# A change to a kernel

A Trainium2 kernel in Tile for eight cores. Each change is traced through the code before it is run; then its result is given, and at the end why.

## The inputs

From the reference program:

~~~python
D_MODEL = 1024
BATCH = 1
SEQ = 1024
DEPTH = 1
D_MIX = D_MODEL
DIL_HEAD_DIM = 64
DIL_HEADS = (D_MIX // 2) // DIL_HEAD_DIM
DIL_WIDTH = DIL_HEADS * DIL_HEAD_DIM
DIL_BRANCHES = ((128, 1), (512, 4), (2048, 16))
MLA_NOPE = 128
MLA_ROPE = 64
MLA_QK_DIM = MLA_NOPE + MLA_ROPE
MLA_V_DIM = 128
MLA_HEADS = (D_MIX - DIL_WIDTH) // MLA_V_DIM
MLA_WIDTH = MLA_HEADS * MLA_V_DIM
MLA_Q_RANK = 256
MLA_KV_RANK = 128
ROPE_BASE = 10000.0
REL_BUCKETS = 32
REL_MAX_DIST = 2048
D_FF = 2816
FFN_RESID = 0.5
Q_BLOCK = 128
EPS = 1e-6
IN_COLS = 3 * DIL_WIDTH + MLA_Q_RANK + MLA_KV_RANK + MLA_ROPE
kernel_name = "hymba_dilated_mla_macaron"
_drawn_inputs = setup_float32
def setup_float32(seed: int = 0) -> dict:
    key = jax.random.key(0)
    ks = jax.random.split(key, 24)
    f32 = jnp.float32
    def w(k, shape, fan_in):
        return jax.random.normal(k, (DEPTH,) + shape, f32) * fan_in ** -0.5
    def g(k, dim):
        return 1.0 + 0.02 * jax.random.normal(k, (DEPTH, dim), f32)
    return {
        "x": jax.random.normal(ks[0], (BATCH, SEQ, D_MODEL), f32),
        "ffn1_norm": g(ks[1], D_MODEL),
        "ffn1_w_gate": w(ks[2], (D_MODEL, D_FF), D_MODEL),
        "ffn1_w_up": w(ks[3], (D_MODEL, D_FF), D_MODEL),
        "ffn1_w_down": w(ks[4], (D_FF, D_MODEL), D_FF),
        "mix_norm": g(ks[5], D_MODEL),
        "w_in": w(ks[6], (D_MODEL, IN_COLS), D_MODEL),
        "dil_q_norm": g(ks[7], DIL_HEAD_DIM),
        "dil_k_norm": g(ks[8], DIL_HEAD_DIM),
        "rel_bias": 0.2 * jax.random.normal(ks[9], (DIL_HEADS, REL_BUCKETS), f32),
        "mla_q_a_norm": g(ks[10], MLA_Q_RANK),
        "mla_w_q_b": w(ks[11], (MLA_Q_RANK, MLA_HEADS * MLA_QK_DIM), MLA_Q_RANK),
        "mla_kv_a_norm": g(ks[12], MLA_KV_RANK),
        "mla_w_kv_b": w(ks[13], (MLA_KV_RANK, MLA_HEADS * (MLA_NOPE + MLA_V_DIM)), MLA_KV_RANK),
        "mla_q_norm": g(ks[14], MLA_QK_DIM),
        "mla_k_norm": g(ks[15], MLA_QK_DIM),
        "out_norm_dil": g(ks[16], DIL_WIDTH),
        "out_norm_mla": g(ks[17], MLA_WIDTH),
        "w_out": w(ks[18], (D_MIX, D_MODEL), D_MIX),
        "ffn2_norm": g(ks[19], D_MODEL),
        "ffn2_w_gate": w(ks[20], (D_MODEL, D_FF), D_MODEL),
        "ffn2_w_up": w(ks[21], (D_MODEL, D_FF), D_MODEL),
        "ffn2_w_down": w(ks[22], (D_FF, D_MODEL), D_FF),
    }
def setup_float32(seed=0):
    import zlib
    import numpy as np
    out = dict(_drawn_inputs(seed))
    spreads = {}
    factors = {'ffn1_norm': 4.865,
     'dil_q_norm': 5.832,
     'dil_k_norm': 6.389,
     'mla_q_a_norm': 5.551,
     'mla_kv_a_norm': 3.82,
     'mla_q_norm': 6.075,
     'mla_k_norm': 6.414,
     'out_norm_dil': 107.705,
     'out_norm_mla': 113.059,
     'ffn2_norm': 27.362,
     'rel_bias': 3.199}
    for name, (base, spread) in spreads.items():
        noise = np.random.default_rng([zlib.crc32(name.encode()), seed]).standard_normal(out[name].shape)
        drawn = base * np.exp(spread * noise) if base else spread * noise
        out[name] = __import__('jax').numpy.asarray(drawn.astype(out[name].dtype))
    for name, factor in factors.items():
        out[name] = (out[name] * factor).astype(out[name].dtype)
    return out
def setup_inputs():
    return {k: jnp.asarray(v).astype(jnp.bfloat16) for k, v in setup_float32(0).items()}
~~~

## The kernel

This version passes the check below. Parts that the changes do not touch are left out, as marked.

~~~python
import math
import ml_dtypes
import numpy as np
from concourse import bass, mybir
BF = mybir.dt.bfloat16
F16 = mybir.dt.float16
F32 = mybir.dt.float32
AF = mybir.ActivationFunctionType
ALU = mybir.AluOpType
AX = mybir.AxisListType
EPS = 1e-6
NEG = -30000.0
G = [list(range(8))]
def input_shard_spec():
    return {
        "x": (None, "core_a", None),
        "ffn1_w_gate": (None, None, ("core_b", "hbm")),
        "ffn1_w_up": (None, None, ("core_b", "hbm")),
        "ffn1_w_down": (None, ("core_b", "hbm"), None),
        "rel_bias": (("core_a", "core_b", "hbm"), None),
    }
def _bucket(dist):
    max_exact = 16
    d = np.maximum(dist, 1).astype(np.float32)
    large = max_exact + (np.log(d / max_exact) / np.log(2048 / max_exact) * 16).astype(np.int32)
    large = np.minimum(large, 31)
    return np.where(dist < max_exact, dist, large).astype(np.int32)
def _tables():
    i = np.arange(1152)
    d = 1023 - i
    dc = np.maximum(d, 0)
    mult = (dc <= 128).astype(int) + ((dc % 4 == 0) & (dc <= 512)) + (dc % 16 == 0)
# ... lines 33 to 42 left out
        pos = 128 * b2 + 16 * s + 8 * j + u8
# ... lines 44 to 47 left out
        pos = (128 * (p // 16) + 16 * c + p % 16).astype(np.float32)
# ... lines 49 to 54 left out
    jsel = np.zeros((64, 2, 128), np.float32)
# ... lines 56 to 59 left out
def kernel(tc, ins, outs):
    nc = tc.nc
    out = outs[0]
    PE, V, S, P, SY = nc.tensor, nc.vector, nc.scalar, nc.gpsimd, nc.sync
# ... lines 64 to 72 left out
    def after(ins, on, sync=False):
        tc.add_manual_dep(ins.ins, on.ins.name, mybir.DependencyInfo(mybir.DependencyClass.Sync if sync else mybir.DependencyClass.NoSync, mybir.DependencyReason.DATA))
        return ins
    last_tab = [None]
    def tab(ins):
        if last_tab[0] is not None:
            after(ins, last_tab[0])
        last_tab[0] = ins
        return ins
    from contextlib import ExitStack
    with ExitStack() as st:
        cst = st.enter_context(tc.sbuf_pool(name="cst", bufs=1))
        wk = st.enter_context(tc.sbuf_pool(name="wk", bufs=2))
        big = st.enter_context(tc.sbuf_pool(name="big", bufs=1))
        dram = st.enter_context(tc.tile_pool(name="dram", bufs=1, space=bass.MemoryType.DRAM))
        def bt(shape, off, name, dt=BF):
            return big.tile(shape, dt, name=name, offset=off)
        HF = F16
# ... lines 91 to 103 left out
        w_out = bt([128, 8, 1024], 0, "w_out")
# ... lines 105 to 108 left out
        identb = cst.tile([128, 128], BF, name="identb")
        SY.dma_start(out=xh[:, 0, :], in_=xr[:, 0])
        SY.dma_start(out=identb[:], in_=c_id[:, :])
        for b in range(1, 4):
            SY.dma_start(out=xh[:, b, :], in_=xr[:, b])
        nrm1 = cst.tile([8, 128], BF, name="nrm1")
        S.dma_start(out=nrm1[:], in_=ins["ffn1_norm"][0:1, :].rearrange("o (k p) -> (o k) p", p=128))
        tab(S.preload_act_table_set("natural_log_exp_and_others"))
        epsT = cst.tile([128, 1], F32, name="epsT")
        V.memset(epsT[:], EPS)
        nrm = cst.tile([32, 128], BF, name="nrm")
# ... lines 120 to 122 left out
        for lo, hi in ((0, 256), (256, 512), (512, 640)):
            SY.dma_start(out=wg[:, :, lo:hi], in_=wgd[:, :, lo:hi])
            SY.dma_start(out=wu[:, :, lo:hi], in_=wud[:, :, lo:hi])
        SY.dma_start(out=wl[:, :, 0:64], in_=wgd[:, :, 640:704])
        SY.dma_start(out=wl[:, :, 64:128], in_=wud[:, :, 640:704])
        def rows(name, r0, k, w=128, lo=0):
            SY.dma_start(out=nrm[r0:r0 + k, 0:w], in_=ins[name][0:1, lo:lo + k * w].rearrange("o (k p) -> (o k) p", p=w))
        rows("mix_norm", 0, 8)
# ... lines 131 to 139 left out
        rb = cst.tile([34, 1], BF, name="rb")
        P.memset(rb[:], 1.0)
        SY.dma_start(out=rb[0:32, :], in_=ins["rel_bias"][:, :].rearrange("o n -> n o"))
        oh = bt([34, 1152], 0, "oh", F16)
        SY.dma_start(out=oh[:], in_=c_oh[:, :])
        wdd = ins["ffn1_w_down"][0]
        SY.dma_start(out=wd[:, 0:5, :], in_=wdd[0:640, :].rearrange("(k p) f -> p k f", p=128))
        SY.dma_start(out=wd[64:128, 5, :], in_=wdd[640:704, :])
        P.memset(wd[0:64, 5, :], 0.0)
        P.memset(h1[0:64, 5, :], 0.0)
        esel = cst.tile([128, 4, 128], HF, name="esel")
        SY.dma_start(out=esel[:], in_=c_esel[:, :, :])
        jsel = cst.tile([64, 2, 128], F32, name="jsel")
        SY.dma_start(out=jsel[:], in_=c_jsel[:, :, :])
        nhalf = cst.tile([128, 1], F32, name="nhalf")
        P.memset(nhalf[:], -0.5)
        maskt = cst.tile([128, 256], HF, name="maskt")
        SY.dma_start(out=maskt[:], in_=c_mask[bass.ds(pid & 1, 1), :, :].rearrange("o p f -> (o p) f"))
        rope = cst.tile([128, 64], F32, name="rope")
        SY.dma_start(out=rope[:], in_=c_rope[bass.ds(pid, 1), :, :].rearrange("o p f -> (o p) f"))
        rg = cst.tile([128, 2, 64], BF, name="rg")
        SY.dma_start(out=rg[:, 0, :], in_=ins["mla_q_norm"][0:1, 128:192].partition_broadcast(128))
        SY.dma_start(out=rg[:, 1, :], in_=ins["mla_k_norm"][0:1, 128:192].partition_broadcast(128))
        wid = ins["w_in"][0].rearrange("(k p) f -> p k f", p=128)
        for lo, hi in ((1536, 1984), (0, 512), (512, 1024), (1024, 1536)):
            SY.dma_start(out=w_in[:, :, lo:hi], in_=wid[:, :, lo:hi])
        SY.dma_start(out=w_qb[:], in_=ins["mla_w_q_b"][0].rearrange("(k p) f -> p k f", p=128))
        SY.dma_start(out=w_kvb[:], in_=ins["mla_w_kv_b"][0])
# ... lines 168 to 170 left out
        CH = [(0, 512), (512, 512), (1024, 512), (1536, 512), (2048, 512), (2560, 256)]
        offs = [53248, 69632, 86016, 102400, 118784, 135168]
        g2, u2w = {}, {}
        last_pre, gate_on = [None], [None]
        def pre(ins):
            if last_pre[0] is not None:
                after(ins, last_pre[0])
            if gate_on[0] is not None:
                after(ins, gate_on[0], True)
            last_pre[0] = ins
        def load_g(i):
            lo, n = CH[i]
            g2[i] = bt([128, 8, n], offs[i], f"g2_{i}")
            pre(SY.dma_start(out=g2[i][:], in_=g2d[:, :, lo:lo + n]))
        def load_u(i):
            lo, n = CH[i]
            u2w[i] = bt([128, 8, n], offs[i] + 16 * n, f"u2_{i}")
            pre(SY.dma_start(out=u2w[i][:], in_=u2d[:, :, lo:lo + n]))
        wd2k = {}
        def load_d(i, off, n=4):
            a = bt([128, n, 1024], off, f"wd2_{i}")
            pre(SY.dma_start(out=a[:], in_=d2d[:, 4 * i:4 * i + n, :]))
            for k in range(n):
                wd2k[4 * i + k] = a[:, k, :]
        load_g(0)
        def rsq(dst, src, dim, bias):
            tab(S.activation(out=dst, in_=src, func=AF.Ln, scale=1.0 / dim, bias=bias))
            tab(S.activation(out=dst, in_=dst, func=AF.Exp, scale=-0.5))
        ident = cst.tile([128, 128], F16, name="ident")
        gT1 = cst.tile([128, 8], F32, name="gT1")
        gT = cst.tile([128, 32], F32, name="gT")
        ps = tc.psum_pool(name="ps1", bufs=1, reuse_waits="tile")
        with ps as pp:
            V.tensor_copy(ident[:], identb[:])
            gps = pp.tile([128, 8], BF, name="gps", tag="tp", bufs=2)
            PE.transpose(gps[:], nrm1[:], identb[0:8, 0:8])
            V.tensor_copy(gT1[:], gps[:])
            rx = cst.tile([128, 4], F32, name="rx")
            sx = cst.tile([128, 4], F32, name="sx")
            xn, tps = [], []
            def nrm_x(b):
                if b % 2 == 0:
                    junk = wk.tile([128, 1024], BF, name="junk", bufs=1)
                    S.activation(out=junk[:], in_=xh[:, b, :], func=AF.Square, accum_out=sx[:, b:b + 1])
                else:
                    junk2 = wk.tile([128, 1024], BF, name="junk2", bufs=1)
# ... lines 217 to 220 left out
                tp = pp.tile([128, 8, 128], HF, name="tp", tag="tp", bufs=2)
                for k in range(8):
                    PE.transpose(tp[:, k, :], t[:, 128 * k:128 * (k + 1)], ident[:])
                tps.append(tp)
            def ev_x(b):
                tp, bs = tps[b], slice(128 * b, 128 * (b + 1))
                nv = 5
                V.tensor_tensor(out=xT[:, 0:nv, bs], in0=tp[:, 0:nv], in1=gT1[:, 0:nv].unsqueeze(2).to_broadcast([128, nv, 128]), op=ALU.mult)
                for k in range(nv, 8):
                    S.activation(out=xT[:, k, bs], in_=tp[:, k], func=AF.Copy, scale=gT1[:, k:k + 1])
            nrm_x(0); nrm_x(1); ev_x(0); ev_x(1)
            pgu = [[pp.tile([128, 512], F32, name="pg", tag="A", bufs=4) for _ in range(2)] for _ in range(2)]
            def gu_half(m, h):
                for w, t in ((wg, pgu[m][0]), (wu, pgu[m][1])):
                    for k in range(8):
                        PE.matmul(t[:, 256 * h:256 * (h + 1)], w[:, k, 128 * m:128 * (m + 1)], xT[:, k, 256 * h:256 * (h + 1)], start=k == 0, stop=k == 7)
# ... lines 237 to 242 left out
            def prep_a():
                gps = pp.tile([128, 32], BF, name="gps", tag="tp", bufs=2)
                PE.transpose(gps[:], nrm[:], identb[0:32, 0:32])
                V.tensor_copy(gT[:], gps[:])
                gd = cst.tile([64, 1], F32, name="gd")
                V.scalar_tensor_tensor(out=gd[:], in0=gT[0:64, 27:28], scalar=-0.125, in1=gT[0:64, 28:29], op0=ALU.mult, op1=ALU.mult)
                gn = cst.tile([128, 1], F32, name="gn")
                V.scalar_tensor_tensor(out=gn[:], in0=gT[:, 29:30], scalar=192 ** -0.5, in1=gT[:, 30:31], op0=ALU.mult, op1=ALU.mult)
                return gd, gn
            tb = cst.tile([128, 1024], F16, name="tb")
            def prep_tb():
                rbb = wk.tile([34, 128], BF, name="rbb", bufs=1)
                V.tensor_copy(rbb[:], rb[:].to_broadcast([34, 128]))
                gdr = dram.tile([128, 1152], F16, name="gdr")
                grow = bt([128, 1152], 4096, "grow", F16)
                for c in range(3):
                    cs = slice(384 * c, 384 * (c + 1))
                    pb = pp.tile([128, 384], F32, name="pb", tag="B", bufs=2)
# ... lines 261 to 265 left out
            rt = cst.tile([128, 2, 2, 64], F32, name="rt")
            def prep_rope():
                cosb, sinb = rope[:, 0:32], rope[:, 32:64]
                for i, sc in ((0, 192 ** -0.5), (1, 1.0)):
                    V.scalar_tensor_tensor(out=rt[:, i, 0, 0:32], in0=rg[:, i, 0:32], scalar=sc, in1=cosb, op0=ALU.mult, op1=ALU.mult)
                    V.scalar_tensor_tensor(out=rt[:, i, 0, 32:64], in0=rg[:, i, 32:64], scalar=sc, in1=cosb, op0=ALU.mult, op1=ALU.mult)
                    V.scalar_tensor_tensor(out=rt[:, i, 1, 0:32], in0=rg[:, i, 32:64], scalar=-sc, in1=sinb, op0=ALU.mult, op1=ALU.mult)
                    V.scalar_tensor_tensor(out=rt[:, i, 1, 32:64], in0=rg[:, i, 0:32], scalar=sc, in1=sinb, op0=ALU.mult, op1=ALU.mult)
            for m in range(5):
                if m < 2:
                    pg, pu = pgu[m]
                else:
                    pg = pp.tile([128, 512], F32, name="pg", tag="A", bufs=4)
                    pu = pp.tile([128, 512], F32, name="pu", tag="A", bufs=4)
# ... lines 280 to 282 left out
                sg = wk.tile([128, 512], HF, name="sg")
# ... lines 284 to 290 left out
            pg = pp.tile([128, 512], F32, name="pg", tag="A", bufs=4)
            for k in range(8):
                PE.matmul(pg[:], wl[:, k, :], xT[:, k, :], start=k == 0, stop=k == 7)
            sg = wk.tile([128, 512], HF, name="sg")
# ... lines 295 to 298 left out
            CP = [(0, 512), (512, 256), (768, 256)]
            x1 = cst.tile([128, 1024], F32, name="x1")
            with tc.collective(replica_groups=G, shared_outs=[r_[:] for r_ in rcv], sems=3) as cc:
                for c, (lo, w) in enumerate(CP):
                    cs = slice(lo, lo + w)
                    for b in range(4):
                        pd = pp.tile([128, 512], F32, name="pd", tag="B", bufs=2)
# ... lines 306 to 308 left out
                    inc = cc.remote_dma_broadcast_einops(rcv[c][:], snd[c][:], remote_sem=cc.sems[c], rearrange="R (S u) b f -> S (R u) b f", sizes={"u": 16})
                    cc.wait_inc(cc.sems[c], inc, acquire=[rcv[c][:]])
            hT = cst.tile([128, 8, 128], HF, name="hT", tag="hT")
            ss1 = cst.tile([128, 2], F32, name="ss1")
            px = [None, None]
            hp = None
            for c, (lo, w) in enumerate(CP):
                if c < 2:
                    hp = pp.tile([128, 4, 128], F32, name="hp", tag="A", bufs=4)
                    px[c] = pp.tile([128, 512], F32, name="px", tag="B", bufs=2)
# ... lines 319 to 327 left out
                if c != 1:
                    i = min(c, 1)
                    junk = wk.tile([128, 1024], BF, name="junk", bufs=1)
# ... lines 331 to 334 left out
            E = cst.tile([128, 3], F32, name="E")
            eE = cst.tile([128, 3], F32, name="eE")
# ... lines 337 to 339 left out
            def proj(lo, n):
                t = pp.tile([128, 512], F32, name="pj", tag="A", bufs=4)
                for k in range(8):
                    PE.matmul(t[:, 0:n], hT[:, k, :], w_in[:, k, lo:lo + n], start=k == 0, stop=k == 7)
                return t
# ... lines 345 to 359 left out
            OT = bt([128, 8, 128], o, "OT", HF); o += 2048
            with tc.collective(replica_groups=G, shared_outs=[rD[:], vD[:], rB[:], q1[:], k1[:], vM[:]], sems=6) as cc:
                pm = proj(1536, 448)
                cn = wk.tile([128, 384], HF, name="cn", bufs=1)
                V.tensor_copy(cn[:], pm[:, 0:384])
                sl = wk.tile([128, 3], F32, name="sl")
                for i, (lo, hi) in enumerate(((0, 256), (256, 384), (384, 448))):
                    junk = wk.tile([128, 1024], BF, name="junk", bufs=1)
                    S.activation(out=junk[:, 0:hi - lo], in_=pm[:, lo:hi], func=AF.Square, accum_out=sl[:, i:i + 1])
                pe_k = wk.tile([128, 64], F32, name="pe_k", bufs=1)
                S.copy(pe_k[:], pm[:, 384:448])
                def dil_sq(t):
                    sq = wk.tile([128, 512], F32, name="dsq", bufs=1)
                    S.activation(out=sq[:], in_=t[:], func=AF.Square)
                    s8 = wk.tile([128, 8], F32, name="s8")
                    V.tensor_reduce(out=s8[:], in_=sq[:].rearrange("p (h c) -> p h c", h=8), axis=AX.X, op=ALU.add)
                    rsq(s8[:], s8[:], 64, eE[:, 0:1])
                    return s8
                def dil_norm(t, s8):
                    qn = wk.tile([128, 512], HF, name="qn", tag="qn")
                    V.tensor_tensor(out=qn[:].rearrange("p (h c) -> p h c", h=8), in0=t[:].rearrange("p (h c) -> p h c", h=8), in1=s8[:].unsqueeze(2).to_broadcast([128, 8, 64]), op=ALU.mult)
                    return qn
                def dil_tr(qn):
                    tq = pp.tile([64, 8, 128], HF, name="tp", tag="tp", bufs=2)
                    for hh in range(8):
                        PE.transpose(tq[:, hh, :], qn[:, 64 * hh:64 * (hh + 1)], ident[:])
                    return tq
                tpq = proj(0, 512)
                tp = pp.tile([128, 3, 128], HF, name="tp", tag="tp", bufs=2)
                for k in range(3):
                    PE.transpose(tp[:, k, :], cn[:, 128 * k:128 * (k + 1)], ident[:])
                cT = wk.tile([128, 3, 128], HF, name="cT", bufs=1)
# ... lines 392 to 396 left out
                R2 = cst.tile([128, 2], F32, name="R2")
                tab(S.activation(out=R2[:], in_=E[:, 0:2], func=AF.Ln))
                tab(S.activation(out=R2[:], in_=R2[:], func=AF.Exp, scale=-0.5))
                pq = [pp.tile([128, 384], F32, name="pq", tag="B", bufs=2) for _ in range(2)]
                pk = [pp.tile([128, 512], F32, name="pkv", tag="A", bufs=4) for _ in range(2)]
# ... lines 402 to 407 left out
                rho = cst.tile([128, 3], F32, name="rho")
# ... lines 409 to 413 left out
                u1 = wk.tile([128, 64], F32, name="u1", bufs=1)
                u2 = wk.tile([128, 64], F32, name="u2", bufs=1)
# ... lines 416 to 419 left out
                s4 = wk.tile([128, 4], F32, name="s4")
                for hh in range(4):
                    junk = wk.tile([128, 1024], BF, name="junk", bufs=1)
                    S.activation(out=junk[:, 0:192], in_=pq[hh // 2][:, 192 * (hh % 2):192 * (hh % 2) + 192], func=AF.Square, accum_out=s4[:, hh:hh + 1])
                rsq(s4[:], s4[:], 192, eE[:, 2:3])
                qf = wk.tile([128, 4, 192], HF, name="qf", bufs=1)
                t1 = wk.tile([128, 4, 64], F32, name="t1", bufs=1)
                t2 = wk.tile([128, 4, 64], F32, name="t2", bufs=1)
# ... lines 428 to 439 left out
                s4k = wk.tile([128, 4], F32, name="s4k")
                for hh in range(4):
                    junk = wk.tile([128, 1024], BF, name="junk", bufs=1)
# ... lines 443 to 453 left out
                inc = cc.remote_dma_broadcast_einops(rD[:], sD[:], remote_sem=cc.sems[0], rearrange="R p S f -> S p R f")
                cc.wait_inc(cc.sems[0], inc, acquire=[rD[:]])
                S.activation(out=sV[:].rearrange("p s f -> p (s f)"), in_=tv[:], func=AF.Copy, scale=R2[:, 0:1])
                inc = cc.remote_dma_broadcast_einops(vD[:], sV[:], remote_sem=cc.sems[1], rearrange="R (b u) S f -> S (R u) b f", sizes={"u": 16})
                cc.wait_inc(cc.sems[1], inc, acquire=[vD[:]])
                tq1 = pp.tile([128, 4, 128], HF, name="tp", tag="tp", bufs=2)
                for hh in range(4):
                    PE.transpose(tq1[:, hh, :], qf[:, hh, 0:128], ident[:])
                kf = wk.tile([128, 4, 192], HF, name="kf", bufs=1)
                rkp = wk.tile([128, 4], F32, name="rkp", bufs=1)
# ... lines 464 to 469 left out
                tq2 = pp.tile([64, 4, 128], HF, name="tp", tag="tp", bufs=2)
# ... lines 471 to 476 left out
                tk2 = pp.tile([64, 4, 128], HF, name="tp", tag="tp", bufs=2)
# ... lines 478 to 480 left out
                tk1 = pp.tile([128, 4, 128], HF, name="tp", tag="tp", bufs=2)
                for hh in range(4):
                    PE.transpose(tk1[:, hh, :], kf[:, hh, 0:128], ident[:])
                V.tensor_copy(sA[:, :, 64:192].rearrange("p (h j) f -> p h j f", j=2), tk1[:].unsqueeze(2).to_broadcast([128, 4, 2, 128]))
                for c in range(2):
                    kv = pk[c][:].rearrange("p (h c) -> p h c", h=2)
                    S.activation(out=sA[:, 4 * c:4 * c + 4, 192:320].rearrange("p (h j) f -> p h j f", j=2), in_=kv[:, :, 128:256].unsqueeze(2).to_broadcast([128, 2, 2, 128]), func=AF.Copy, scale=R2[:, 1:2])
                inc = cc.remote_dma_broadcast_einops(rB[:], sB[:], remote_sem=cc.sems[2], rearrange="R p S f -> S p R f")
                cc.wait_inc(cc.sems[2], inc, acquire=[rB[:]])
                inc = cc.remote_dma_broadcast_einops(q1[:], sA[:, :, 0:64], remote_sem=cc.sems[3], rearrange="R p S f -> S p R f")
                cc.wait_inc(cc.sems[3], inc, acquire=[q1[:]])
                inc = cc.remote_dma_broadcast_einops(k1[:], sA[:, :, 64:192], remote_sem=cc.sems[4], rearrange="R p S f -> S p R f")
                cc.wait_inc(cc.sems[4], inc, acquire=[k1[:]])
                inc = cc.remote_dma_broadcast_einops(vM[:], sA[:, :, 192:320], remote_sem=cc.sems[5], rearrange="R (b u) S f -> S (R u) b f", sizes={"u": 16})
                cc.wait_inc(cc.sems[5], inc, acquire=[vM[:]])
        with tc.psum_pool(name="ps2", bufs=1, reuse_waits="tile") as pp, \
             tc.collective(replica_groups=G, shared_outs=[Od[:], Om[:]], sems=2) as cc:
            cnt = [0]
            last_o = [None]
            def softmax_pv(Sp, n, vt, vw, dest, nm, sc):
                i = cnt[0] % 3
                cnt[0] += 1
                l = wk.tile([128, 1], F32, name="l")
                pb = bt([128, 1024], 40960 + 2048 * i, f"Pb{cnt[0]}", HF)
                tab(S.activation(out=pb[:, 0:n], in_=Sp[:, 0:n], func=AF.Exp, bias=nm[:], scale=sc, accum_out=l[:]))
                rl = wk.tile([128, 1], F32, name="rl")
                V.reciprocal(rl[:], l[:])
                kb = n // 128
                tp = pp.tile([128, 8, 128], HF, name="tp", tag="tp", bufs=2)
                for k in range(kb):
                    PE.transpose(tp[:, k, :], pb[:, 128 * k:128 * (k + 1)], ident[:])
                pt = bt([128, 8, 128], 47104 + 2048 * i, f"PT{cnt[0]}", HF)
                V.tensor_copy(pt[:, 0:kb, :], tp[:, 0:kb, :])
                po = pp.tile([128, 128], F32, name="po", tag="po", bufs=2)
                for k in range(kb):
                    PE.matmul(po[:, 0:vw], pt[:, k, :], vt[:, k, :], start=k == 0, stop=k == kb - 1)
                last_o[0] = S.activation(out=dest, in_=po[:, 0:vw], func=AF.Copy, scale=rl[:])
            dq = rD[:].rearrange("c s (w b u) -> c w b s u", w=2, b=8)
            qD = bt([64, 8, 128], 145408, "qD", HF)
            for i in (6, 4, 2, 0):
                P.tensor_copy(qD[:, i:i + 2, :].rearrange("c b (s u) -> c b s u", u=16), dq[:, 0, i:i + 2])
            k1v = k1[:].rearrange("c s (b u) -> c b s u", u=16)
            k2v = rB[:, :, 64:192].rearrange("c s (b u) -> c b s u", u=16)
            q1c = bt([128, 4, 128], 137216, "q1c", HF)
            q2c = bt([64, 4, 128], 138240, "q2c", HF)
            P.tensor_copy(q1c[:].rearrange("c q (s w) -> c q s w", w=16), q1[:].rearrange("c s (q w) -> c q s w", w=16))
            P.tensor_copy(q2c[:].rearrange("c q (s w) -> c q s w", w=16), rB[:, :, 0:64].rearrange("c s (q w) -> c q s w", w=16))
            def dil_block(i):
                n = 128 * (i + 1)
                Sp = pp.tile([128, 1024], F32, name="Sp", tag="S", bufs=2)
                for lo in range(0, n, 512):
                    w = min(512, n - lo)
                    kbs = slice(lo // 128, (lo + w) // 128)
                    PE.matmul(Sp[:, lo:lo + w], qD[:, i, :], dq[:, 1, kbs], start=True, stop=True)
                nm = wk.tile([128, 1], F32, name="nm")
                x0 = 896 - 128 * i
                V.tensor_tensor_reduce(out=Sp[:, 0:n], in0=Sp[:, 0:n], in1=tb[:, x0:x0 + n], scale=1.0, scalar=3.0e38, op0=ALU.add, op1=ALU.min, accum_out=nm[:])
                softmax_pv(Sp, n, vD, 64, oD[:, i, :], nm, -1.0)
            def mla_block(qq):
                n = 256 * (qq + 1)
                Sp = pp.tile([128, 1024], F32, name="Sp", tag="S", bufs=2)
                for lo in range(0, n, 512):
                    w = min(512, n - lo)
                    kbs = slice(lo // 128, (lo + w) // 128)
                    last = lo + w == n
                    PE.matmul(Sp[:, lo:lo + w], q1c[:, qq, :], k1v[:, kbs], start=True, stop=False)
                    PE.matmul(Sp[:, lo:lo + w], q2c[:, qq, :], k2v[:, kbs], start=False, stop=not last)
                    if last:
                        PE.matmul(Sp[:, n - 256:n], ident[:], maskt[:], start=False, stop=True)
                nm = wk.tile([128, 1], F32, name="nm")
                V.tensor_reduce(out=nm[:], in_=Sp[:, 0:n], axis=AX.X, op=ALU.max, negate=True)
                softmax_pv(Sp, n, vM, 128, oM[:, qq, :], nm, 1.0)
            dil_block(7); dil_block(6); dil_block(5)
            gate_on[0] = last_o[0]
            wod = ins["w_out"][0].rearrange("(k p) f -> p k f", p=128)
            pre(SY.dma_start(out=w_out[:, 0:4], in_=wod[:, 0:4]))
            pre(SY.dma_start(out=w_out[:, 4:8], in_=wod[:, 4:8]))
            load_u(2)
            mla_block(3); dil_block(4); dil_block(3); mla_block(2)
            dil_block(2); dil_block(1); dil_block(0)
            inc = cc.remote_dma_broadcast_einops(Od[:], oD[:], remote_sem=cc.sems[0], rearrange="R (S u) b f -> S (b u) R f", sizes={"u": 16})
            cc.wait_inc(cc.sems[0], inc, acquire=[Od[:]])
            mla_block(1)
            gate_on[0] = last_o[0]
            load_g(3)
            mla_block(0)
            inc = cc.remote_dma_broadcast_einops(Om[:], oM[:], remote_sem=cc.sems[1], rearrange="R (S w) q f -> S (q w) R f", sizes={"w": 16})
            cc.wait_inc(cc.sems[1], inc, acquire=[Om[:]])
        with tc.psum_pool(name="ps3", bufs=1, reuse_waits="tile") as pp:
            omv = Om[:].rearrange("p (h j) f -> p j h f", j=2)
            tp = pp.tile([128, 4, 128], HF, name="tp", tag="tp", bufs=2)
            for k in range(4):
                PE.transpose(tp[:, k, :], Od[:, 2 * k:2 * k + 2, :].rearrange("p r f -> p (r f)"), ident[:])
            V.tensor_tensor(out=OT[:, 0:4, :], in0=tp[:], in1=gT[:, 16:20].unsqueeze(2).to_broadcast([128, 4, 128]), op=ALU.mult)
            junk = wk.tile([128, 1024], BF, name="junk", bufs=1)
            rd = wk.tile([128, 1], F32, name="ssd")
            S.activation(out=junk[:, 0:512], in_=Od[:].rearrange("p r f -> p (r f)"), func=AF.Square, accum_out=rd[:])
            rsq(rd[:], rd[:], 512, epsT[:])
            yd = []
            for c in range(2):
                cs = slice(512 * c, 512 * (c + 1))
                py = pp.tile([128, 512], F32, name="py", tag="A", bufs=4)
                for k in range(4):
                    PE.matmul(py[:], OT[:, k, :], w_out[:, k, cs], start=k == 0, stop=k == 3)
                V.scalar_tensor_tensor(out=x1[:, cs], in0=py[:], scalar=rd[:], in1=x1[:, cs], op0=ALU.mult, op1=ALU.add)
            tp = pp.tile([128, 4, 2, 64], HF, name="tp", tag="tp", bufs=2)
            for hh in range(4):
                for j in range(2):
                    PE.transpose(tp[:, hh, j, :], omv[:, j, hh], ident[0:64, 0:64])
            for hh in range(4):
                V.tensor_scalar(out=OT[:, 4 + hh, :].rearrange("p (b j u) -> p j b u", b=8, j=2), in0=tp[:, hh].rearrange("p j (b u) -> p j b u", u=8), scalar1=gT[:, 20 + hh:21 + hh], scalar2=None, op0=ALU.mult)
            ssm = wk.tile([64, 2], F32, name="ssm")
            for j in range(2):
                junk = wk.tile([128, 1024], BF, name="junk", bufs=1)
                gate_on[0] = S.activation(out=junk[0:64, 0:512].rearrange("p (h f) -> p h f", h=4), in_=omv[:, j], func=AF.Square, accum_out=ssm[:, j:j + 1])
            load_u(3); load_g(4); load_u(4); load_g(5); load_u(5)
            load_d(0, 16384); load_d(1, 24576); load_d(2, 32768); load_d(3, 143360); load_d(4, 151552); load_d(5, 159744, 2)
            prm = pp.tile([128, 1], F32, name="prm", tag="tp", bufs=2)
            for j in range(2):
                PE.matmul(prm[:], jsel[:, j, :], ssm[:, j:j + 1], start=j == 0, stop=j == 1)
            rm = wk.tile([128, 1], F32, name="rm")
            rsq(rm[:], prm[:], 512, epsT[:])
            tab(S.preload_act_table_set("silu_and_others"))
            x2b = cst.tile([128, 1024], HF, name="x2b", tag="x1b")
            ss2 = cst.tile([128, 2], F32, name="ss2")
            hT2 = cst.tile([128, 8, 128], HF, name="hT2", tag="hT")
            for c in range(2):
                cs = slice(512 * c, 512 * (c + 1))
                py = pp.tile([128, 512], F32, name="py", tag="A", bufs=4)
                for k in range(4, 8):
                    PE.matmul(py[:], OT[:, k, :], w_out[:, k, cs], start=k == 4, stop=k == 7)
                V.scalar_tensor_tensor(out=x2b[:, cs], in0=py[:], scalar=rm[:], in1=x1[:, cs], op0=ALU.mult, op1=ALU.add)
                junk = wk.tile([128, 1024], BF, name="junk", bufs=1)
                S.activation(out=junk[:, 0:512], in_=x2b[:, cs], func=AF.Square, accum_out=ss2[:, c:c + 1])
                tp = pp.tile([128, 4, 128], HF, name="tp", tag="tp", bufs=2)
                for k in range(4):
                    PE.transpose(tp[:, k, :], x2b[:, 512 * c + 128 * k:512 * c + 128 * (k + 1)], ident[:])
                V.tensor_tensor(out=hT2[:, 4 * c:4 * c + 4, :], in0=tp[:], in1=gT[:, 8 + 4 * c:12 + 4 * c].unsqueeze(2).to_broadcast([128, 4, 128]), op=ALU.mult)
            r2 = wk.tile([128, 1], F32, name="ss2s")
            V.tensor_tensor(out=r2[:], in0=ss2[:, 0:1], in1=ss2[:, 1:2], op=ALU.add)
            P.tensor_scalar(out=r2[:], in0=r2[:], scalar1=1.0 / 1024, scalar2=EPS, op0=ALU.mult, op1=ALU.add)
            P.tensor_tensor(out=r2[:], in0=r2[:], in1=nhalf[:], op=ALU.pow)
            h2T = bt([128, 22, 128], 163840, "h2T")
            for i, (lo, n) in enumerate(CH):
                pg = pp.tile([128, 512], F32, name="pg", tag="A", bufs=4)
                pu = pp.tile([128, 512], F32, name="pu", tag="A", bufs=4)
                for w, t in ((g2[i], pg), (u2w[i], pu)):
                    for k in range(8):
                        PE.matmul(t[:, 0:n], hT2[:, k, :], w[:, k, :], start=k == 0, stop=k == 7)
                sg = wk.tile([128, 512], HF, name="sg")
                tab(S.activation(out=sg[:, 0:n], in_=pg[:, 0:n], func=AF.Silu, scale=r2[:]))
                h2 = wk.tile([128, 512], BF, name="h2", tag="qn")
                V.scalar_tensor_tensor(out=h2[:, 0:n], in0=pu[:, 0:n], scalar=r2[:], in1=sg[:, 0:n], op0=ALU.mult, op1=ALU.mult)
                tp = pp.tile([128, 4, 128], BF, name="tp", tag="tp", bufs=2)
                nb = n // 128
                for k in range(nb):
                    PE.transpose(tp[:, k, :], h2[:, 128 * k:128 * (k + 1)], identb[:])
                V.tensor_copy(h2T[:, lo // 128:lo // 128 + nb, :], tp[:, 0:nb, :])
            ov = out[0].rearrange("(b p) f -> p b f", b=8)
            FP = [(0, 384), (384, 256), (640, 256), (896, 128)]
            fin, fo = [], 0
            for c, (lo, w) in enumerate(FP):
                fin.append(bt([128, 8, w], fo, f"fin{c}")); fo += 16 * w
            with tc.collective(replica_groups=G, shared_outs=[f_[:] for f_ in fin], sems=4) as cc:
                for c, (lo, w) in enumerate(FP):
                    cs = slice(lo, lo + w)
                    py = pp.tile([128, 512], F32, name="py", tag="B", bufs=2)
                    for k in range(22):
                        PE.matmul(py[:, 0:w], h2T[:, k, :], wd2k[k][:, cs], start=k == 0, stop=k == 21)
                    yo = cst.tile([128, w], BF, name=f"yo{c}")
                    V.scalar_tensor_tensor(out=yo[:], in0=py[:, 0:w], scalar=0.5, in1=x2b[:, cs], op0=ALU.mult, op1=ALU.add)
                    inc = cc.remote_dma_broadcast_einops(fin[c][:], yo[:], remote_sem=cc.sems[c], repeat="R (b u) f -> S (R u) b f", sizes={"u": 16})
                    cc.wait_inc(cc.sems[c], inc, acquire=[fin[c][:]])
                    SY.dma_start(out=ov[:, :, cs], in_=fin[c][:])
~~~

## The check

Each version is built for the chip and then run in the instruction-level simulator with its race detector on. The run must end, and the outputs must be finite and agree with the reference within bounds. A version can fail by a data race, a semaphore race, a deadlock, NaN or inf, wrong values, a read of memory that it has not written, or a refusal by the build. The simulator fills memory that was never written with NaN and refuses most reads of bytes that still belong to an earlier tile. Tile gives a tile its slot at its first write; tiles of one tag take their slots in the order in which the code first writes them, while other ready work may be reordered; a deadlock over slots is found when the kernel is built. The race detector takes semaphore waits and drains, with what follows from them, as order. Queue order serves between TensorE's matmuls and transposes, except in the row-tile case below; on another engine it does not order a compute instruction's write after an earlier compute instruction's read, whatever the distance. It also counts as data races, when nothing orders them, two engines on one PSUM bank and 32-partition quadrant, reads included; two matmuls from different row tiles of one tiling mode into one bank and quadrant; and two Pool instructions in which different Q7 cores both read or both write the same 16 partitions, the cores being counted from each operand's start partition. A wait on an engine's compute instruction covers its earlier compute instructions. Most reads of SBUF or PSUM bytes last written under another tensor's name are refused, padding included.

## Change 1, to the kernel above

~~~diff
--- before.py
+++ after.py
@@ -79,6 +79,18 @@
             after(ins, last_tab[0])
         last_tab[0] = ins
         return ins
+    class Seq:
+        def __init__(self, eng):
+            self.eng, self.last = eng, None
+        def __getattr__(self, name):
+            f = getattr(self.eng, name)
+            def g(*a, **k):
+                ins = f(*a, **k)
+                if self.last is not None:
+                    after(ins, self.last)
+                self.last = ins
+                return ins
+            return g
     from contextlib import ExitStack
     with ExitStack() as st:
         cst = st.enter_context(tc.sbuf_pool(name="cst", bufs=1))
@@ -193,9 +205,9 @@
             for k in range(n):
                 wd2k[4 * i + k] = a[:, k, :]
         load_g(0)
-        def rsq(dst, src, dim, bias):
-            tab(S.activation(out=dst, in_=src, func=AF.Ln, scale=1.0 / dim, bias=bias))
-            tab(S.activation(out=dst, in_=dst, func=AF.Exp, scale=-0.5))
+        def rsq(dst, src, dim, bias, eng=S):
+            tab(eng.activation(out=dst, in_=src, func=AF.Ln, scale=1.0 / dim, bias=bias))
+            tab(eng.activation(out=dst, in_=dst, func=AF.Exp, scale=-0.5))
         ident = cst.tile([128, 128], F16, name="ident")
         gT1 = cst.tile([128, 8], F32, name="gT1")
         gT = cst.tile([128, 32], F32, name="gT")
@@ -495,26 +507,8 @@
                 cc.wait_inc(cc.sems[5], inc, acquire=[vM[:]])
         with tc.psum_pool(name="ps2", bufs=1, reuse_waits="tile") as pp, \
              tc.collective(replica_groups=G, shared_outs=[Od[:], Om[:]], sems=2) as cc:
-            cnt = [0]
             last_o = [None]
-            def softmax_pv(Sp, n, vt, vw, dest, nm, sc):
-                i = cnt[0] % 3
-                cnt[0] += 1
-                l = wk.tile([128, 1], F32, name="l")
-                pb = bt([128, 1024], 40960 + 2048 * i, f"Pb{cnt[0]}", HF)
-                tab(S.activation(out=pb[:, 0:n], in_=Sp[:, 0:n], func=AF.Exp, bias=nm[:], scale=sc, accum_out=l[:]))
-                rl = wk.tile([128, 1], F32, name="rl")
-                V.reciprocal(rl[:], l[:])
-                kb = n // 128
-                tp = pp.tile([128, 8, 128], HF, name="tp", tag="tp", bufs=2)
-                for k in range(kb):
-                    PE.transpose(tp[:, k, :], pb[:, 128 * k:128 * (k + 1)], ident[:])
-                pt = bt([128, 8, 128], 47104 + 2048 * i, f"PT{cnt[0]}", HF)
-                V.tensor_copy(pt[:, 0:kb, :], tp[:, 0:kb, :])
-                po = pp.tile([128, 128], F32, name="po", tag="po", bufs=2)
-                for k in range(kb):
-                    PE.matmul(po[:, 0:vw], pt[:, k, :], vt[:, k, :], start=k == 0, stop=k == kb - 1)
-                last_o[0] = S.activation(out=dest, in_=po[:, 0:vw], func=AF.Copy, scale=rl[:])
+            PEq, Vq, Sq = Seq(PE), Seq(V), Seq(S)
             dq = rD[:].rearrange("c s (w b u) -> c w b s u", w=2, b=8)
             qD = bt([64, 8, 128], 145408, "qD", HF)
             for i in (6, 4, 2, 0):
@@ -525,97 +519,144 @@
             q2c = bt([64, 4, 128], 138240, "q2c", HF)
             P.tensor_copy(q1c[:].rearrange("c q (s w) -> c q s w", w=16), q1[:].rearrange("c s (q w) -> c q s w", w=16))
             P.tensor_copy(q2c[:].rearrange("c q (s w) -> c q s w", w=16), rB[:, :, 0:64].rearrange("c s (q w) -> c q s w", w=16))
-            def dil_block(i):
-                n = 128 * (i + 1)
-                Sp = pp.tile([128, 1024], F32, name="Sp", tag="S", bufs=2)
+            order = [(0, 7), (0, 6), (0, 5), (1, 3), (0, 4), (0, 3), (1, 2), (0, 2), (0, 1), (0, 0), (1, 1), (1, 0)]
+            NB = len(order)
+            Sps, nms, pbs, ls, tps, pts, pos = ({} for _ in range(7))
+            blk = lambda x: (256 if order[x][0] else 128) * (order[x][1] + 1)
+            def st_qk(x):
+                mla, i = order[x]
+                n = blk(x)
+                Sps[x] = Sp = pp.tile([128, 1024], F32, name="Sp", tag="S", bufs=3)
                 for lo in range(0, n, 512):
                     w = min(512, n - lo)
                     kbs = slice(lo // 128, (lo + w) // 128)
-                    PE.matmul(Sp[:, lo:lo + w], qD[:, i, :], dq[:, 1, kbs], start=True, stop=True)
-                nm = wk.tile([128, 1], F32, name="nm")
-                x0 = 896 - 128 * i
-                V.tensor_tensor_reduce(out=Sp[:, 0:n], in0=Sp[:, 0:n], in1=tb[:, x0:x0 + n], scale=1.0, scalar=3.0e38, op0=ALU.add, op1=ALU.min, accum_out=nm[:])
-                softmax_pv(Sp, n, vD, 64, oD[:, i, :], nm, -1.0)
-            def mla_block(qq):
-                n = 256 * (qq + 1)
-                Sp = pp.tile([128, 1024], F32, name="Sp", tag="S", bufs=2)
-                for lo in range(0, n, 512):
-                    w = min(512, n - lo)
-                    kbs = slice(lo // 128, (lo + w) // 128)
+                    if not mla:
+                        PEq.matmul(Sp[:, lo:lo + w], qD[:, i, :], dq[:, 1, kbs], start=True, stop=True)
+                        continue
                     last = lo + w == n
-                    PE.matmul(Sp[:, lo:lo + w], q1c[:, qq, :], k1v[:, kbs], start=True, stop=False)
-                    PE.matmul(Sp[:, lo:lo + w], q2c[:, qq, :], k2v[:, kbs], start=False, stop=not last)
+                    PEq.matmul(Sp[:, lo:lo + w], q1c[:, i, :], k1v[:, kbs], start=True, stop=False)
+                    PEq.matmul(Sp[:, lo:lo + w], q2c[:, i, :], k2v[:, kbs], start=False, stop=not last)
                     if last:
-                        PE.matmul(Sp[:, n - 256:n], ident[:], maskt[:], start=False, stop=True)
-                nm = wk.tile([128, 1], F32, name="nm")
-                V.tensor_reduce(out=nm[:], in_=Sp[:, 0:n], axis=AX.X, op=ALU.max, negate=True)
-                softmax_pv(Sp, n, vM, 128, oM[:, qq, :], nm, 1.0)
-            dil_block(7); dil_block(6); dil_block(5)
-            gate_on[0] = last_o[0]
-            wod = ins["w_out"][0].rearrange("(k p) f -> p k f", p=128)
-            pre(SY.dma_start(out=w_out[:, 0:4], in_=wod[:, 0:4]))
-            pre(SY.dma_start(out=w_out[:, 4:8], in_=wod[:, 4:8]))
-            load_u(2)
-            mla_block(3); dil_block(4); dil_block(3); mla_block(2)
-            dil_block(2); dil_block(1); dil_block(0)
-            inc = cc.remote_dma_broadcast_einops(Od[:], oD[:], remote_sem=cc.sems[0], rearrange="R (S u) b f -> S (b u) R f", sizes={"u": 16})
-            cc.wait_inc(cc.sems[0], inc, acquire=[Od[:]])
-            mla_block(1)
-            gate_on[0] = last_o[0]
-            load_g(3)
-            mla_block(0)
+                        PEq.matmul(Sp[:, n - 256:n], ident[:], maskt[:], start=False, stop=True)
+            def st_max(x):
+                mla, i = order[x]
+                n, Sp = blk(x), Sps[x]
+                nms[x] = nm = wk.tile([128, 1], F32, name="nm", bufs=3)
+                if mla:
+                    Vq.tensor_reduce(out=nm[:], in_=Sp[:, 0:n], axis=AX.X, op=ALU.max, negate=True)
+                else:
+                    x0 = 896 - 128 * i
+                    Vq.tensor_tensor_reduce(out=Sp[:, 0:n], in0=Sp[:, 0:n], in1=tb[:, x0:x0 + n], scale=1.0, scalar=3.0e38, op0=ALU.add, op1=ALU.min, accum_out=nm[:])
+            def st_exp(x):
+                n = blk(x)
+                ls[x] = wk.tile([128, 1], F32, name="l", bufs=3)
+                pbs[x] = bt([128, 1024], 40960 + 2048 * (x % 3), f"Pb{x}", HF)
+                tab(Sq.activation(out=pbs[x][:, 0:n], in_=Sps[x][:, 0:n], func=AF.Exp, bias=nms[x][:], scale=1.0 if order[x][0] else -1.0, accum_out=ls[x][:]))
+            def st_tr(x):
+                tps[x] = pp.tile([128, 8, 128], HF, name="tp", tag="tp", bufs=1)
+                for k in range(blk(x) // 128):
+                    PEq.transpose(tps[x][:, k, :], pbs[x][:, 128 * k:128 * (k + 1)], ident[:])
+            def st_ev(x):
+                kb = blk(x) // 128
+                pts[x] = bt([128, 8, 128], 47104 + 2048 * (x % 3), f"PT{x}", HF)
+                Vq.tensor_copy(pts[x][:, 0:kb, :], tps[x][:, 0:kb, :])
+                Vq.reciprocal(ls[x][:], ls[x][:])
+            def st_pv(x):
+                vt, vw = (vM, 128) if order[x][0] else (vD, 64)
+                kb = blk(x) // 128
+                pos[x] = pp.tile([128, 128], F32, name="po", tag="po", bufs=1)
+                for k in range(kb):
+                    PEq.matmul(pos[x][:, 0:vw], pts[x][:, k, :], vt[:, k, :], start=k == 0, stop=k == kb - 1)
+            def st_out(x):
+                mla, i = order[x]
+                dest, vw = (oM[:, i, :], 128) if mla else (oD[:, i, :], 64)
+                last_o[0] = Sq.activation(out=dest, in_=pos[x][:, 0:vw], func=AF.Copy, scale=ls[x][:])
+            for x in range(3):
+                st_qk(x)
+                st_max(x)
+                st_exp(x)
+            for x in range(NB):
+                st_tr(x)
+                if x + 3 < NB:
+                    st_qk(x + 3)
+                st_ev(x)
+                if x + 3 < NB:
+                    st_max(x + 3)
+                if x > 0:
+                    st_pv(x - 1)
+                if x + 3 < NB:
+                    st_exp(x + 3)
+                if x > 0:
+                    st_out(x - 1)
+                if x == 3:
+                    gate_on[0] = last_o[0]
+                    wod = ins["w_out"][0].rearrange("(k p) f -> p k f", p=128)
+                    pre(SY.dma_start(out=w_out[:, 0:4], in_=wod[:, 0:4]))
+                    pre(SY.dma_start(out=w_out[:, 4:8], in_=wod[:, 4:8]))
+                    load_u(2)
+                if x == 10:
+                    inc = cc.remote_dma_broadcast_einops(Od[:], oD[:], remote_sem=cc.sems[0], rearrange="R (S u) b f -> S (b u) R f", sizes={"u": 16})
+                    cc.wait_inc(cc.sems[0], inc, acquire=[Od[:]])
+            st_pv(NB - 1)
+            st_out(NB - 1)
             inc = cc.remote_dma_broadcast_einops(Om[:], oM[:], remote_sem=cc.sems[1], rearrange="R (S w) q f -> S (q w) R f", sizes={"w": 16})
             cc.wait_inc(cc.sems[1], inc, acquire=[Om[:]])
         with tc.psum_pool(name="ps3", bufs=1, reuse_waits="tile") as pp:
+            PEq, Vq, Sq = Seq(PE), Seq(V), Seq(S)
             omv = Om[:].rearrange("p (h j) f -> p j h f", j=2)
             tp = pp.tile([128, 4, 128], HF, name="tp", tag="tp", bufs=2)
             for k in range(4):
-                PE.transpose(tp[:, k, :], Od[:, 2 * k:2 * k + 2, :].rearrange("p r f -> p (r f)"), ident[:])
-            V.tensor_tensor(out=OT[:, 0:4, :], in0=tp[:], in1=gT[:, 16:20].unsqueeze(2).to_broadcast([128, 4, 128]), op=ALU.mult)
+                PEq.transpose(tp[:, k, :], Od[:, 2 * k:2 * k + 2, :].rearrange("p r f -> p (r f)"), ident[:])
+            Vq.tensor_tensor(out=OT[:, 0:4, :], in0=tp[:], in1=gT[:, 16:20].unsqueeze(2).to_broadcast([128, 4, 128]), op=ALU.mult)
             junk = wk.tile([128, 1024], BF, name="junk", bufs=1)
             rd = wk.tile([128, 1], F32, name="ssd")
-            S.activation(out=junk[:, 0:512], in_=Od[:].rearrange("p r f -> p (r f)"), func=AF.Square, accum_out=rd[:])
-            rsq(rd[:], rd[:], 512, epsT[:])
-            yd = []
+            Sq.activation(out=junk[:, 0:512], in_=Od[:].rearrange("p r f -> p (r f)"), func=AF.Square, accum_out=rd[:])
+            rsq(rd[:], rd[:], 512, epsT[:], Sq)
+            pyd = []
             for c in range(2):
                 cs = slice(512 * c, 512 * (c + 1))
                 py = pp.tile([128, 512], F32, name="py", tag="A", bufs=4)
                 for k in range(4):
-                    PE.matmul(py[:], OT[:, k, :], w_out[:, k, cs], start=k == 0, stop=k == 3)
-                V.scalar_tensor_tensor(out=x1[:, cs], in0=py[:], scalar=rd[:], in1=x1[:, cs], op0=ALU.mult, op1=ALU.add)
+                    PEq.matmul(py[:], OT[:, k, :], w_out[:, k, cs], start=k == 0, stop=k == 3)
+                Vq.scalar_tensor_tensor(out=x1[:, cs], in0=py[:], scalar=rd[:], in1=x1[:, cs], op0=ALU.mult, op1=ALU.add)
             tp = pp.tile([128, 4, 2, 64], HF, name="tp", tag="tp", bufs=2)
             for hh in range(4):
                 for j in range(2):
-                    PE.transpose(tp[:, hh, j, :], omv[:, j, hh], ident[0:64, 0:64])
+                    PEq.transpose(tp[:, hh, j, :], omv[:, j, hh], ident[0:64, 0:64])
             for hh in range(4):
-                V.tensor_scalar(out=OT[:, 4 + hh, :].rearrange("p (b j u) -> p j b u", b=8, j=2), in0=tp[:, hh].rearrange("p j (b u) -> p j b u", u=8), scalar1=gT[:, 20 + hh:21 + hh], scalar2=None, op0=ALU.mult)
+                Vq.tensor_scalar(out=OT[:, 4 + hh, :].rearrange("p (b j u) -> p j b u", b=8, j=2), in0=tp[:, hh].rearrange("p j (b u) -> p j b u", u=8), scalar1=gT[:, 20 + hh:21 + hh], scalar2=None, op0=ALU.mult)
             ssm = wk.tile([64, 2], F32, name="ssm")
             for j in range(2):
                 junk = wk.tile([128, 1024], BF, name="junk", bufs=1)
-                gate_on[0] = S.activation(out=junk[0:64, 0:512].rearrange("p (h f) -> p h f", h=4), in_=omv[:, j], func=AF.Square, accum_out=ssm[:, j:j + 1])
-            load_u(3); load_g(4); load_u(4); load_g(5); load_u(5)
+                gate_on[0] = Sq.activation(out=junk[0:64, 0:512].rearrange("p (h f) -> p h f", h=4), in_=omv[:, j], func=AF.Square, accum_out=ssm[:, j:j + 1])
+            load_g(3); load_u(3); load_g(4); load_u(4); load_g(5); load_u(5)
             load_d(0, 16384); load_d(1, 24576); load_d(2, 32768); load_d(3, 143360); load_d(4, 151552); load_d(5, 159744, 2)
-            prm = pp.tile([128, 1], F32, name="prm", tag="tp", bufs=2)
-            for j in range(2):
-                PE.matmul(prm[:], jsel[:, j, :], ssm[:, j:j + 1], start=j == 0, stop=j == 1)
-            rm = wk.tile([128, 1], F32, name="rm")
-            rsq(rm[:], prm[:], 512, epsT[:])
-            tab(S.preload_act_table_set("silu_and_others"))
             x2b = cst.tile([128, 1024], HF, name="x2b", tag="x1b")
             ss2 = cst.tile([128, 2], F32, name="ss2")
             hT2 = cst.tile([128, 8, 128], HF, name="hT2", tag="hT")
+            rm = wk.tile([128, 1], F32, name="rm")
+            pys = []
             for c in range(2):
                 cs = slice(512 * c, 512 * (c + 1))
                 py = pp.tile([128, 512], F32, name="py", tag="A", bufs=4)
+                pys.append(py)
                 for k in range(4, 8):
-                    PE.matmul(py[:], OT[:, k, :], w_out[:, k, cs], start=k == 4, stop=k == 7)
-                V.scalar_tensor_tensor(out=x2b[:, cs], in0=py[:], scalar=rm[:], in1=x1[:, cs], op0=ALU.mult, op1=ALU.add)
+                    PEq.matmul(py[:], OT[:, k, :], w_out[:, k, cs], start=k == 4, stop=k == 7)
+                if c == 0:
+                    prm = pp.tile([128, 1], F32, name="prm", tag="tp", bufs=2)
+                    for j in range(2):
+                        PEq.matmul(prm[:], jsel[:, j, :], ssm[:, j:j + 1], start=j == 0, stop=j == 1)
+                    rsq(rm[:], prm[:], 512, epsT[:], Sq)
+                    tab(S.preload_act_table_set("silu_and_others"))
+            for c in range(2):
+                cs = slice(512 * c, 512 * (c + 1))
+                Vq.scalar_tensor_tensor(out=x2b[:, cs], in0=pys[c][:], scalar=rm[:], in1=x1[:, cs], op0=ALU.mult, op1=ALU.add)
+                tp = pp.tile([128, 4, 128], HF, name="tp", tag="tp", bufs=2)
+                for k in range(4):
+                    PEq.transpose(tp[:, k, :], x2b[:, 512 * c + 128 * k:512 * c + 128 * (k + 1)], ident[:])
+                Vq.tensor_tensor(out=hT2[:, 4 * c:4 * c + 4, :], in0=tp[:], in1=gT[:, 8 + 4 * c:12 + 4 * c].unsqueeze(2).to_broadcast([128, 4, 128]), op=ALU.mult)
                 junk = wk.tile([128, 1024], BF, name="junk", bufs=1)
                 S.activation(out=junk[:, 0:512], in_=x2b[:, cs], func=AF.Square, accum_out=ss2[:, c:c + 1])
-                tp = pp.tile([128, 4, 128], HF, name="tp", tag="tp", bufs=2)
-                for k in range(4):
-                    PE.transpose(tp[:, k, :], x2b[:, 512 * c + 128 * k:512 * c + 128 * (k + 1)], ident[:])
-                V.tensor_tensor(out=hT2[:, 4 * c:4 * c + 4, :], in0=tp[:], in1=gT[:, 8 + 4 * c:12 + 4 * c].unsqueeze(2).to_broadcast([128, 4, 128]), op=ALU.mult)
             r2 = wk.tile([128, 1], F32, name="ss2s")
             V.tensor_tensor(out=r2[:], in0=ss2[:, 0:1], in1=ss2[:, 1:2], op=ALU.add)
             P.tensor_scalar(out=r2[:], in0=r2[:], scalar1=1.0 / 1024, scalar2=EPS, op0=ALU.mult, op1=ALU.add)
@@ -641,12 +682,13 @@
             fin, fo = [], 0
             for c, (lo, w) in enumerate(FP):
                 fin.append(bt([128, 8, w], fo, f"fin{c}")); fo += 16 * w
+            PEq = Seq(PE)
             with tc.collective(replica_groups=G, shared_outs=[f_[:] for f_ in fin], sems=4) as cc:
                 for c, (lo, w) in enumerate(FP):
                     cs = slice(lo, lo + w)
                     py = pp.tile([128, 512], F32, name="py", tag="B", bufs=2)
                     for k in range(22):
-                        PE.matmul(py[:, 0:w], h2T[:, k, :], wd2k[k][:, cs], start=k == 0, stop=k == 21)
+                        PEq.matmul(py[:, 0:w], h2T[:, k, :], wd2k[k][:, cs], start=k == 0, stop=k == 21)
                     yo = cst.tile([128, w], BF, name=f"yo{c}")
                     V.scalar_tensor_tensor(out=yo[:], in0=py[:, 0:w], scalar=0.5, in1=x2b[:, cs], op0=ALU.mult, op1=ALU.add)
                     inc = cc.remote_dma_broadcast_einops(fin[c][:], yo[:], remote_sem=cc.sems[c], repeat="R (b u) f -> S (R u) b f", sizes={"u": 16})
~~~

### Trace

1. Hunks in the diff's order.
   - Hunk 1 adds `Seq`, a wrapper that chains each instruction to the wrapper's previous one through `after(ins, self.last)`.
   - Hunk 2 gives `rsq` an `eng` argument, default `S`.
   - Hunk 3 removes `cnt` and `softmax_pv` and makes `PEq, Vq, Sq`.
   - Hunk 4 replaces `dil_block`/`mla_block` with stages over 12 blocks. PSUM tags become `S` bufs 3, `tp` bufs 1, `po` bufs 1; SBUF tags `nm` and `l` become bufs 3; `Pb`/`PT` keep three rotating offsets; `rl` goes and the reciprocal is in place in `l`; `load_g(3)` moves to ps3.
   - The same hunk, in ps3, wraps engines in fresh `Seq`s, moves `prm`/`rsq(rm)` after the first second-half matmul group, and splits the `x2b` loop.
   - Hunk 5 makes the last matmuls a new `PEq` chain.

2. `Seq`. `__getattr__` is reached only for names not set on the object, so `eng` and `last` resolve normally. `after` with its default `sync=False` adds a NoSync edge. That is a scheduling order: the later instruction cannot be placed before the earlier one. The chain for `Sq` is thus exactly the order in which the code calls `Sq`. `tab` adds a second chain over `ins`, whose order agrees with the code order too.

3. PSUM space in ps2. `Sp` is 1024 fp32, 4096 bytes, two banks; three slots take 6 banks. `tp` is 8*128*2 = 2048 bytes, one bank, one slot. `po` is 512 bytes padded to one bank, one slot. 6 + 1 + 1 = 8, the whole of PSUM as the Trainium skill's PSUM page sizes it (8 banks of 2 KiB). It fits.

4. Block sizes and indices. `blk(0)` for `(0, 7)` is 1024; `blk(3)` for `(1, 3)` is 1024; `blk(9)` for `(0, 0)` is 128; `blk(11)` for `(1, 0)` is 256. The matmul slices stay at most 512 columns, one bank each. In a 768-wide mla block, lo = 512 gives w = 256 and `last`, and the mask adds into columns 512 to 767, as before. The scales agree: 1.0 for mla, -1.0 for dilated.

5. Does the `S` tag with three slots close a circle? `st_qk(3)` needs the slot of `Sps[0]`, whose last reader is `st_exp(0)`. PE order is qk(0), qk(1), qk(2), tr(0), qk(3). `st_exp(0)` stands in the preamble, before anything that depends on qk(3). No circle through `S`.

6. `tp` with one slot: PE runs tr(0), qk(3), tr(1). tr(1) needs `st_ev(0)`'s copy, and `Vq` runs max(0), max(1), max(2), ev(0), reciprocal(0), max(3), ev(1). ev(0) needs only tr(0). `po` with one slot: pv(1) needs out(0); `Sq` has out(0) in trip 1 and PE has pv(1) in trip 2. On tags `tp` and `po` alone the order is consistent.

7. `nm` with three slots: `st_max(3)` writes the fourth `nm` and needs `nms[0]` released; its last reader is `st_exp(0)`, already earlier in `Sq`. That ring is deep enough.

8. `l` with three slots: who reads it last? The lines for block x are `accum_out=ls[x][:]` in `st_exp`, `Vq.reciprocal(ls[x][:], ls[x][:])` in `st_ev`, and `scale=ls[x][:]` in `st_out`. Before the change, `l` died at the reciprocal and `rl` carried the result. Now `l` lives until `st_out(x)`. So the question is whether `st_exp(3)` can get a slot.

9. `Sq` by hand.
   - Preamble: exp(0), exp(1), exp(2). Slots of `l`: 0 to `ls[0]`, 1 to `ls[1]`, 2 to `ls[2]`.
   - Trip x = 0: `st_exp(x + 3)` gives exp(3). The guard `if x > 0` skips `st_pv` and `st_out`. exp(3) is the first write of `ls[3]`, so a fourth slot is asked for.
   - Trip x = 1: exp(4), then out(0).
   - Trip x = 2: exp(5), then out(1).
   - Trip x = 8: exp(11), then out(7); the last trip x = 11 has out(10) only, then out(11) after the loop.
   In steady state, at exp(x + 3) the tiles l(x-1), l(x), l(x+1), l(x+2) are still needed and l(x+3) is new: five live tiles against three slots.

10. Can any other order save exp(3)? exp(3) needs `ls[0]` released, and the release depends on all accessors of `ls[0]`, `st_out(0)` included. `st_out(0)` is `Sq.activation(... scale=ls[x][:])`, chained after exp(4) by `after(ins, self.last)`, and exp(4) is chained after exp(3) by both `Sq` and `tab`. So exp(3) waits for out(0), out(0) for exp(4), exp(4) for exp(3). The NoSync edges forbid the scheduler from pulling out(0) forward. A closed circle on every schedule.

11. Is the slot count perhaps larger? The tile call is `wk.tile([128, 1], F32, name="l", bufs=3)` with no tag of its own, inside one function. Every call comes from the same line with the same name, so all share one tag with three slots. Whether the tag is taken from the name or from the calling line, it is the same for all twelve blocks. Three is final.

12. Remaining places. `Pb` at offset 40960 + 2048*(x % 3): exp(3) rewrites `Pb0`'s bytes, read by tr(0), which comes earlier and does not depend on exp(3). `PT` at 47104 + 2048*(x % 3): ev(3) rewrites `PT0`, read by pv(0) in trip 1, while ev(3) is in trip 3. Both rings hold.

13. Sends. At x = 10, `st_out(9)` has been issued, and index 9 is `(0, 0)`, the last dilated block, so all of `oD` has been written by then. `oM` is complete after out(11). The gate at x = 3 takes `last_o[0]` = out(2), which is block `(0, 5)`, the same point as before. `load_g(3)` now stands before `load_u(3)` with the ps3 gate, so `g2[3]` exists before its reader.

14. ps3. Tag `tp` is first written in the order Od transposes, omv transposes, `prm`, two `x2b` transposes, then the six `h2` transposes of the `CH` loop, with each user before its successor's wait in the code's order. Tag `A` with four slots takes the four `py` tiles without reuse. `rm` is written by `rsq` on `Sq` before `x2b` reads it. `pyd` is never read. `pow` on Pool and the ss2 lines are unchanged. The last `PEq` chain runs in the code's order, with `B` slots released by the `yo` instructions outside the chain. No fault there.

15. Weighing. The ring of `l` is certain to close on itself: exp(3) cannot have a slot until out(0), which the chain puts after exp(4). Slot deadlocks are found when the kernel is built, so this comes ahead of any run-time fault, and none of those was found. The forecast is a deadlock over tag `l`, reported at build.

Verdict before the run: it deadlocks (chance of passing: 3 in 100).

### Result

The version deadlocked.

~~~text
concourse.bass_interp.DeadlockException: Deadlock detected!
Tile l_913 (needed by I-915, InstActivation from kernel.py::88) is waiting for a slot of tag 'l' (without tag= or offset=, a tile's tag is its name) of pool 'wk' (bufs=3); all of that tag's slots are held by l_874, l_882, l_890.
Tile po_959 (needed by I-960, InstMatmult from kernel.py::88) is waiting for a slot of tag 'po' (without tag= or offset=, a tile's tag is its name) of pool 'ps2' (bufs=1); all of that tag's slots are held by po_932.
If the tiles on a line above must be live at the same time, raise bufs= for their tag or give some of them another tag.
Core 0, ins I-943, InstActivation from kernel.py::88 deadlocked waiting for instruction I-915, InstActivation from kernel.py::88 to start in instruction I-943
Core 0, ins I-944, InstActivation from kernel.py::88 deadlocked waiting for instruction I-943, InstActivation from kernel.py::88 to start in instruction I-944
Core 0, ins I-969, InstActivation from kernel.py::88 deadlocked waiting for instruction I-944, InstActivation from kernels/tile_
~~~

## Trying a fix

Steps 8 to 10 found it: `l_913` is `ls[3]` for exp(3), I-915, with `l_874`, `l_882`, `l_890` unreleased; out(0) follows exp(4). `po_959` waits on `po_932` as a consequence. The message is cut. By step 9's count, five slots are needed.

~~~diff
--- before.py
+++ after.py
@@ -550,5 +550,5 @@
             def st_exp(x):
                 n = blk(x)
-                ls[x] = wk.tile([128, 1], F32, name="l", bufs=3)
+                ls[x] = wk.tile([128, 1], F32, name="l", bufs=5)
                 pbs[x] = bt([128, 1024], 40960 + 2048 * (x % 3), f"Pb{x}", HF)
                 tab(Sq.activation(out=pbs[x][:, 0:n], in_=Sps[x][:, 0:n], func=AF.Exp, bias=nms[x][:], scale=1.0 if order[x][0] else -1.0, accum_out=ls[x][:]))
~~~

With five slots exp(3) and exp(4) start freely, and exp(5) needs `ls[0]`, whose out(0) precedes it; every later trip repeats that. `po` then frees too. The two extra [128, 1] slots cost little SBUF, though left-out tiles hide the total. Rings `S`, `nm`, `tp`, `po`, `Pb` and `PT` release in code order. A race or fault hidden behind the deadlock is the remaining risk, and a modest one. Chance of passing: 88 in 100.

The patched version passed the check.

The run confirms that five slots of `l` let the build order every activation, and that the hidden race or fault the forecast allowed for did not appear; the patched version was not run on a chip. The patch cures the fault and gives up nothing of the change; its cost is two more [128, 1] slots. A separate `rl` tile for the reciprocal, as before the change, is another place to mend; it was not run.

## Why change 1 failed

The rule that decides the case is Tile's release rule: a slot returns only after every accessor of its tile. Before the change, the last reader of `l` was `V.reciprocal(rl[:], l[:])`, and the output was scaled by `rl`, so no slot of `l` waited for the output activation. Nor did a `Seq` chain hold that activation behind later exps.

On a chip. The build stops while the instructions are being ordered, so no program exists and nothing reaches a chip.

The trace in hindsight. Steps 8 to 10 decided it, and the run bears out step 9's count: the patched version has exactly those five slots. Step 11 left open whether the tag comes from the name or from the calling line; the message says that without `tag=` or `offset=` a tile's tag is its name. Step 6 holds for `po`: its line in the message was a consequence, and the patched version keeps that one slot. Steps 3, 5, 7 and 12, which closed the PSUM total of 8 banks and the rings of `Sp`, `nm`, `Pb` and `PT`, agree with the patched version, which passes with all of them as they were.

To carry over. When a change fixes or alters the order of instructions on an engine, or moves a tile's last read later, count the tiles of that tag live at each first write against its `bufs`, and check that the freeing instruction is not chained behind the one that waits.
